# A change to a kernel

A Trainium2 kernel in Tile. Each change is traced through the code before it is run; then its result is given, and at the end why.

## The reference

~~~python
import jax, jax.numpy as jnp
from jax import lax
import numpy as np
D_MODEL = 1024
BATCH = 1
SEQ = 2048
DEPTH = 1
DEC_BATCH = 8
DEC_SEQ = 1
PAST_LEN = 512
PAGE_SIZE = 128
D_MIX = D_MODEL
D_ATT = D_MIX // 2
D_CHK = D_MIX - D_ATT
HEAD_DIM = 64
N_HEADS = D_ATT // HEAD_DIM
CHUNK = 128
CH_GROUP = 128
N_GROUPS = D_CHK // CH_GROUP
Q_BLOCK = 128
EPS = 1e-6
SCALE = HEAD_DIM ** -0.5
SPLIT_IDX = (D_ATT, 2 * D_ATT, 3 * D_ATT, 3 * D_ATT + N_HEADS, 4 * D_ATT + N_HEADS,
             4 * D_ATT + N_HEADS + D_CHK, 4 * D_ATT + N_HEADS + 2 * D_CHK)
D_IN = 4 * D_ATT + N_HEADS + 3 * D_CHK
kernel_name = 'hymba_fox_chunk_gmlp_decode_step'
def rms_norm(x, g):
    xf = x.astype(jnp.float32)
    y = xf * lax.rsqrt(jnp.mean(xf * xf, axis=-1, keepdims=True) + EPS)
    return (y * g.astype(jnp.float32)).astype(x.dtype)
def branch_inputs(x, g_norm, w_in, b_f, g_q, g_k, g_v):
    B, S, _ = x.shape
    h = rms_norm(x, g_norm)
    p = h @ w_in
    q, k, v, fz, za, u, gv, zc = jnp.split(p, SPLIT_IDX, axis=-1)
    q = rms_norm(q.reshape(B, S, N_HEADS, HEAD_DIM), g_q)
    k = rms_norm(k.reshape(B, S, N_HEADS, HEAD_DIM), g_k)
    v = v.reshape(B, S, N_HEADS, HEAD_DIM)
    logf = jax.nn.log_sigmoid((fz + b_f).astype(jnp.float32))
    u = u.reshape(B, S, N_GROUPS, CH_GROUP)
    gv = rms_norm(gv.reshape(B, S, N_GROUPS, CH_GROUP), g_v.reshape(N_GROUPS, CH_GROUP))
    return q, k, v, logf, za, u, gv, zc
def fox_prompt(q, k, v, logf):
    f32 = jnp.float32
    B, S, H, Dh = q.shape
    c = jnp.cumsum(logf, axis=1).transpose(0, 2, 1)
    kf = k.astype(f32)
    vf = v.astype(f32)
    qf = q.astype(f32)
    pos_k = jnp.arange(S)
    def block(i):
        start = i * Q_BLOCK
        qb = lax.dynamic_slice_in_dim(qf, start, Q_BLOCK, axis=1)
        cb = lax.dynamic_slice_in_dim(c, start, Q_BLOCK, axis=2)
        s = jnp.einsum('bqhd,bkhd->bhqk', qb, kf) * SCALE
        s = s + cb[:, :, :, None] - c[:, :, None, :]
        pos_q = start + jnp.arange(Q_BLOCK)
        s = jnp.where(pos_k[None, :] <= pos_q[:, None], s, -jnp.inf)
        pr = jax.nn.softmax(s, axis=-1)
        return jnp.einsum('bhqk,bkhd->bqhd', pr, vf)
    o = lax.map(block, jnp.arange(S // Q_BLOCK))
    return o.transpose(1, 0, 2, 3, 4).reshape(B, S, H, Dh)
def fox_sample(q, k, v, logf, k_past, v_past, logf_past):
    f32 = jnp.float32
    P = k_past.shape[1]
    T = q.shape[1]
    kk = jnp.concatenate([k_past.astype(f32), k.astype(f32)], axis=1)
    vv = jnp.concatenate([v_past.astype(f32), v.astype(f32)], axis=1)
    c = jnp.cumsum(jnp.concatenate([logf_past.astype(f32), logf], axis=1), axis=1).transpose(0, 2, 1)
    s = jnp.einsum('bqhd,bkhd->bhqk', q.astype(f32), kk) * SCALE
    s = s + c[:, :, P:, None] - c[:, :, None, :]
    mask = jnp.arange(P + T)[None, :] <= (P + jnp.arange(T))[:, None]
    s = jnp.where(mask, s, -jnp.inf)
    pr = jax.nn.softmax(s, axis=-1)
    return jnp.einsum('bhqk,bkhd->bqhd', pr, vv)
def chunk_mix(gv, w_s, b_s):
    B, S, G, C = gv.shape
    n = -(-S // CHUNK)
    vp = jnp.pad(gv, ((0, 0), (0, n * CHUNK - S), (0, 0), (0, 0))).reshape(B, n, CHUNK, G, C)
    w = w_s * jnp.tril(jnp.ones((CHUNK, CHUNK), w_s.dtype))
    s = jnp.einsum('gts,bnsgc->bntgc', w, vp) + b_s.T[None, None, :, :, None]
    return s.reshape(B, n * CHUNK, G, C)[:, :S]
def merge(x, attn, za, mix, u, zc, w_out):
    B, S, _ = x.shape
    a = attn.astype(x.dtype).reshape(B, S, D_ATT) * jax.nn.silu(za)
    m = (u * mix.astype(x.dtype)).reshape(B, S, D_CHK) * jax.nn.silu(zc)
    return x + jnp.concatenate([a, m], axis=-1) @ w_out
def setup_inputs(seed: int = 0) -> dict:
    key = jax.random.key(seed)
    ks = jax.random.split(key, 16)
    f32 = jnp.float32
    n_pages = PAST_LEN // PAGE_SIZE
    n_used = DEC_BATCH * n_pages
    n_phys = n_used + (n_used + 3) // 4
    nrm = jax.random.normal
    x_prompt = nrm(ks[0], (BATCH, SEQ, D_MODEL), f32)
    x_sample = nrm(ks[1], (DEC_BATCH, DEC_SEQ, D_MODEL), f32)
    cache_k = nrm(ks[2], (DEPTH, n_phys, PAGE_SIZE, N_HEADS, HEAD_DIM), f32)
    cache_v = nrm(ks[3], (DEPTH, n_phys, PAGE_SIZE, N_HEADS, HEAD_DIM), f32)
    cache_logf = jax.nn.log_sigmoid(3.0 + nrm(ks[4], (DEPTH, n_phys, PAGE_SIZE, N_HEADS), f32))
    page_table = jax.random.permutation(ks[5], n_phys)[:n_used].reshape(DEC_BATCH, n_pages).astype(jnp.int32)
    g_norm = 1.0 + 0.02 * nrm(ks[6], (DEPTH, D_MODEL), f32)
    w_in = nrm(ks[7], (DEPTH, D_MODEL, D_IN), f32) * D_MODEL ** -0.5
    b_f = 3.0 + 0.5 * nrm(ks[8], (DEPTH, N_HEADS), f32)
    g_q = 1.0 + 0.02 * nrm(ks[9], (DEPTH, HEAD_DIM), f32)
    g_k = 1.0 + 0.02 * nrm(ks[10], (DEPTH, HEAD_DIM), f32)
    g_v = 1.0 + 0.02 * nrm(ks[11], (DEPTH, D_CHK), f32)
    w_s = nrm(ks[12], (DEPTH, N_GROUPS, CHUNK, CHUNK), f32) * CHUNK ** -0.5
    b_s = 1.0 + 0.1 * nrm(ks[13], (DEPTH, N_GROUPS, CHUNK), f32)
    w_out = nrm(ks[14], (DEPTH, D_MIX, D_MODEL), f32) * D_MIX ** -0.5
    return {'x_prompt': x_prompt, 'x_sample': x_sample, 'cache_k': cache_k, 'cache_v': cache_v,
            'cache_logf': cache_logf, 'page_table': page_table, 'g_norm': g_norm, 'w_in': w_in,
            'b_f': b_f, 'g_q': g_q, 'g_k': g_k, 'g_v': g_v, 'w_s': w_s, 'b_s': b_s, 'w_out': w_out}
def reference(x_prompt, x_sample, cache_k, cache_v, cache_logf, page_table, g_norm, w_in,
              b_f, g_q, g_k, g_v, w_s, b_s, w_out):
    DB = x_sample.shape[0]
    P = page_table.shape[1] * PAGE_SIZE
    xp, xs = x_prompt, x_sample
    kp_l, vp_l, lp_l, ks_l, vs_l, ls_l, gs_l = [], [], [], [], [], [], []
    for l in range(DEPTH):
        q, k, v, logf, za, u, gv, zc = branch_inputs(xp, g_norm[l], w_in[l], b_f[l], g_q[l], g_k[l], g_v[l])
        attn = fox_prompt(q, k, v, logf)
        mix = chunk_mix(gv, w_s[l], b_s[l])
        xp = merge(xp, attn, za, mix, u, zc, w_out[l])
        kp_l.append(k); vp_l.append(v); lp_l.append(logf)
        q2, k2, v2, logf2, za2, u2, gv2, zc2 = branch_inputs(xs, g_norm[l], w_in[l], b_f[l], g_q[l], g_k[l], g_v[l])
        k_past = cache_k[l][page_table].reshape(DB, P, N_HEADS, HEAD_DIM)
        v_past = cache_v[l][page_table].reshape(DB, P, N_HEADS, HEAD_DIM)
        logf_past = cache_logf[l][page_table].reshape(DB, P, N_HEADS)
        attn2 = fox_sample(q2, k2, v2, logf2, k_past, v_past, logf_past)
        mix2 = chunk_mix(gv2, w_s[l], b_s[l])
        xs = merge(xs, attn2, za2, mix2, u2, zc2, w_out[l])
        ks_l.append(k2); vs_l.append(v2); ls_l.append(logf2); gs_l.append(gv2)
    k_prompt = jnp.stack(kp_l); v_prompt = jnp.stack(vp_l); logf_prompt = jnp.stack(lp_l)
    k_sample = jnp.stack(ks_l); v_sample = jnp.stack(vs_l); logf_sample = jnp.stack(ls_l)
    gv_sample = jnp.stack(gs_l)
    return (xp, xs, k_prompt, v_prompt, logf_prompt, k_sample, v_sample, logf_sample, gv_sample)
_drawn_inputs = setup_inputs
def setup_inputs(seed=0):
    import zlib
    import numpy as np
    out = dict(_drawn_inputs(seed))
    spreads = {}
    factors = {'cache_logf': 3.08, 'g_norm': 2.721, 'g_q': 25.047, 'g_v': 7.463}
    for name, (base, spread) in spreads.items():
        noise = np.random.default_rng([zlib.crc32(name.encode()), seed]).standard_normal(out[name].shape)
        drawn = base * np.exp(spread * noise) if base else spread * noise
        out[name] = __import__('jax').numpy.asarray(drawn.astype(out[name].dtype))
    for name, factor in factors.items():
        out[name] = (out[name] * factor).astype(out[name].dtype)
    return out
~~~

## The kernel

This version passes the check below. Parts that the changes do not touch are left out, as marked.

~~~python
from contextlib import ExitStack
import concourse.bass as bass
import concourse.tile as tile
from concourse import bass_utils, mybir
from concourse.masks import make_identity
from concourse._compat import with_exitstack
F32 = mybir.dt.float32
F32R = mybir.dt.float32r
BF16 = mybir.dt.bfloat16
I32 = mybir.dt.int32
AF = mybir.ActivationFunctionType
ALU = mybir.AluOpType
AX = mybir.AxisListType
PSUM = bass.MemoryType.PSUM
DRAM = bass.MemoryType.DRAM
P = 128
SEQ = 2048
D = 1024
KT = D // P
NT = SEQ // P
NH = 8
HD = 64
NG = 4
EPS = 1e-6
SCALE = HD ** -0.5
BIG = 1e30
DB = 8
NPG = 4
D_IN = 3592
OQ, OK, OV, OF = 0, 512, 1024, 1536
OZA, OU, OGV, OZC = 1544, 2056, 2568, 3080
NCP = 2
FILL = 0.85
LAG = 4600.0
AVLAG = 3
WK = 10
FGAP = 3000.0
NSC = 3
NTP = 2
NAV = 2
KB0 = (0, 4, 12, 24)
QCS = (0, 1, 2, 3)
POOLSUM = (1, 3)
MLEAD = 1.5
MOFF = 0.2
DEC = 7
@with_exitstack
def hymba_step(ctx, tc, x_prompt, x_sample, cache_k, cache_v, cache_logf, page_table, g_norm, w_in,
               b_f, g_q, g_k, g_v, w_s, b_s, w_out,
               y_prompt, y_sample, k_prompt, v_prompt, logf_prompt,
               k_sample, v_sample, logf_sample, gv_sample):
    nc = tc.nc
    n_phys = cache_k.shape[1]
    x = x_prompt[0]
    xs = x_sample.rearrange("b s d -> (b s) d")
    w = w_in[0]
    wo = w_out[0]
    y = y_prompt[0]
    ys = y_sample.rearrange("b s d -> (b s) d")
    k_out = k_prompt[0, 0].rearrange("s h d -> s (h d)")
    v_out = v_prompt[0, 0].rearrange("s h d -> s (h d)")
    lf_out = logf_prompt[0, 0]
    ks_out = k_sample[0].rearrange("b s h d -> (b s) (h d)")
    vs_out = v_sample[0].rearrange("b s h d -> (b s) (h d)")
    lfs_out = logf_sample[0].rearrange("b s h -> (b s) h")
    gvs_out = gv_sample[0].rearrange("b s g c -> (b s) (g c)")
    ck = cache_k[0].rearrange("n p h d -> n p (h d)")
    cv = cache_v[0].rearrange("n p h d -> n p (h d)")
    clf = cache_logf[0]
    const = ctx.enter_context(tc.tile_pool(name="const", bufs=1))
    big = ctx.enter_context(tc.tile_pool(name="big", bufs=16))
    med = ctx.enter_context(tc.tile_pool(name="med", bufs=11))
    wk = ctx.enter_context(tc.tile_pool(name="wk", bufs=WK))
    sm = ctx.enter_context(tc.tile_pool(name="sm", bufs=12))
    dr = ctx.enter_context(tc.tile_pool(name="dr", bufs=1, space=DRAM))
    cnt = [0]
    def tname(t):
        cnt[0] += 1
        return f"{t}_{cnt[0]}"
    def s8(dt=F32, t="s8"):
        return big.tile([P, 2048], dt, tag="s8", name=tname(t))
    def s4(dt=F32, t="s4"):
        return med.tile([P, D], dt, tag="s4", name=tname(t))
    def raw2():
        return med.tile([P, 512], F32, tag="raw", bufs=3, name=tname("raw"))
    def s2(dt=F32, t="s2"):
        return wk.tile([P, 512], dt, tag="t2", name=tname(t))
    def small(n):
        return sm.tile([P, 8], F32, tag="sm", name=tname("sm"))[:, :n]
    pool_of = {}
    def bank(tag, n=512):
        pool, bufs = pool_of[tag]
        return pool.tile([P, n], F32, tag=tag, bufs=bufs, name=tname(tag))
    class Pe:
        clock = 0.0
        waiting = []
    def pe(ns):
        Pe.clock += ns
    def later(ns, fn):
        Pe.waiting.append((Pe.clock + ns, len(Pe.waiting), fn))
    def pump(all_=False):
        while Pe.waiting and (all_ or Pe.waiting[0][0] <= Pe.clock):
            Pe.waiting.pop(0)[2]()
    def mm(out, lhsT, rhs, start, stop, ns):
        nc.tensor.matmul(out, lhsT, rhs, start=start, stop=stop)
        pe(ns)
    def transpose(out, in_, idn):
        nc.tensor.transpose(out, in_, idn)
        pe(109)
    ctx.enter_context(tc.manual_schedule(engines={mybir.EngineType.PE}))
    ident = const.tile([P, P], F32, name="ident")
    make_identity(nc, ident)
    identb = const.tile([P, P], BF16, name="identb")
    nc.vector.tensor_copy(identb, ident)
    maskf = s2(t="maskf")[:, :P]
    nc.gpsimd.memset(maskf, 0.0)
    nc.gpsimd.affine_select(maskf, maskf, pattern=[[-1, P]], compare_op=ALU.is_ge, fill=BIG,
                            base=0, channel_multiplier=1)
    maskb = const.tile([P, 2, P], BF16, name="maskb")
    nc.vector.tensor_copy(maskb[:, 0], maskf)
    maskg = s2(t="maskg")[:, :P]
    nc.gpsimd.memset(maskg, 0.0)
    nc.gpsimd.affine_select(maskg, maskg, pattern=[[1, P]], compare_op=ALU.is_ge, fill=BIG,
                            base=0, channel_multiplier=-1)
    nc.vector.tensor_copy(maskb[:, 1], maskg)
    mhalf = const.tile([P, 8], F32, name="mhalf")
    nc.gpsimd.memset(mhalf, -0.5)
    zero1 = const.tile([P, 1], F32, name="zero1")
    nc.gpsimd.memset(zero1, 0.0)
    pt_sb = const.tile([1, DB * NPG], I32, name="pt_sb")
    nc.gpsimd.dma_start(pt_sb, page_table.rearrange("b n -> (b n)").unsqueeze(0))
    gT = const.tile([P, KT], F32, name="gT")
    nc.scalar.dma_start(gT, g_norm[0].rearrange("(k p) -> p k", p=P), allow_slow_non_contiguous=True)
    gqk = const.tile([P, 2, HD], F32, name="gqk")
    nc.gpsimd.dma_start(gqk[:, 0], g_q[0].partition_broadcast(P))
    nc.gpsimd.dma_start(gqk[:, 1], g_k[0].partition_broadcast(P))
    nc.vector.tensor_scalar(gqk[:, 0], gqk[:, 0], -SCALE, None, op0=ALU.mult)
    bfb = const.tile([P, NH], F32, name="bfb")
    nc.gpsimd.dma_start(bfb, b_f[0].partition_broadcast(P))
    gvT = const.tile([P, NG], F32, name="gvT")
    nc.gpsimd.dma_start(gvT, g_v[0].rearrange("(g c) -> c g", g=NG), allow_slow_non_contiguous=True)
    bsb = const.tile([P, NG, P], F32, name="bsb")
    nc.gpsimd.dma_start(bsb.rearrange("p g t -> p (g t)"),
                        b_s[0].rearrange("g t -> (g t)").partition_broadcast(P))
    w00 = const.tile([DB, NG], F32, name="w00")
    nc.gpsimd.dma_start(w00, w_s[0][:, 0, 0].partition_broadcast(DB), allow_slow_non_contiguous=True)
    fz_all = const.tile([P, NT, NH], F32, name="fz_all")
    last = const.tile([NH, 4], F32, name="last")
    kbias = const.tile([P, NH, 40], F32, name="kbias")
    qref = const.tile([P, NH, 4], F32, name="qref")
    wst = s4(F32R, "wst").rearrange("s (g t) -> s g t", g=NG)
    hTs = const.tile([P, KT, 40], F32R, name="hTs")
    qk_hi = dr.tile([2 * 512, SEQ], F32, name="qk_hi")
    qk_lo = dr.tile([2 * 512, SEQ], F32, name="qk_lo")
    v_st = dr.tile([SEQ, NH, P], F32, name="v_st")
    mixT = dr.tile([512, SEQ], F32, name="mixT")
    mT = dr.tile([512, SEQ], F32, name="mT")
    zT = dr.tile([512, SEQ], F32, name="zT")
    aT = dr.tile([2, 512, SEQ], F32, name="aT")
    cT = dr.tile([NH, SEQ], F32, name="cT")
    rT = dr.tile([NH, SEQ], F32, name="rT")
    p_s = dr.tile([DB, D_IN], F32, name="p_s")
    q_s = dr.tile([DB, 512], F32, name="q_s")
    ones_d = dr.tile([2, SEQ], F32, name="ones_d")
    mrow = dr.tile([NH, 2, SEQ], F32, name="mrow")
    lastd = dr.tile([NH, 4], F32, name="lastd")
    tiny = dr.tile([3, DB, NH], F32, name="tiny")
    def rstd_of(ss, n, rows, inv_n):
        r = small(n)[:rows]
        nc.gpsimd.tensor_scalar(r, ss, inv_n, EPS, op0=ALU.mult, op1=ALU.add)
        nc.gpsimd.tensor_tensor(r, r, mhalf[:rows, :n], op=ALU.pow)
        return r
    def split(hi, lo, src, eng):
        if eng == "act":
            nc.scalar.copy(hi, src)
        else:
            nc.gpsimd.tensor_scalar(hi, src, 1.0, 0.0, op0=ALU.mult, op1=ALU.add)
        nc.vector.tensor_tensor(lo, src, hi.bitcast(F32), op=ALU.subtract)
    def split_weights(hi, lo, src, g, eng):
        if eng == "act":
            nc.scalar.activation(hi, src, AF.Copy, scale=g)
        else:
            nc.gpsimd.tensor_scalar(hi, src, g, 0.0, op0=ALU.mult, op1=ALU.add)
        nc.vector.scalar_tensor_tensor(lo, src, g, hi.bitcast(F32), op0=ALU.mult, op1=ALU.subtract)
    def log_sigmoid(out, z, rows, n):
        a, b, c, e = (s2(t="lsig")[:rows, :n] for _ in range(4))
        nc.vector.tensor_scalar(a, z, -1.0, None, op0=ALU.mult)
        nc.vector.tensor_tensor(a, a, z, op=ALU.min)
        nc.scalar.activation(e, a, AF.Exp, bias=zero1[:rows])
        nc.vector.tensor_scalar(b, e, 2.0, None, op0=ALU.add)
        nc.vector.reciprocal(b, b)
        nc.vector.tensor_tensor(b, b, e, op=ALU.mult)
        nc.vector.tensor_tensor(a, b, b, op=ALU.mult)
        nc.vector.tensor_scalar(c, a, 1.0 / 17.0, None, op0=ALU.mult)
        for k in range(15, 1, -2):
            nc.vector.scalar_tensor_tensor(c, c, 1.0 / k, a, op0=ALU.add, op1=ALU.mult)
        nc.vector.tensor_scalar(b, b, 2.0, None, op0=ALU.mult)
        nc.vector.scalar_tensor_tensor(c, c, 1.0, b, op0=ALU.add, op1=ALU.mult)
        nc.vector.scalar_tensor_tensor(out, z, 0.0, c, op0=ALU.min, op1=ALU.subtract)
    def load_unit(segs, raws=None):
        n = sum(m for _, m in segs)
        out = []
        for k in range(KT):
# ... lines 204 to 210 left out
            split_weights(hi[:, k % 2], lo[:, k % 2], raw, gT[:, k:k + 1], "pool" if k % 2 else "act")
            out.append((hi[:, k % 2], lo[:, k % 2]))
        return out
    hT = []
    def norm_tile(xa, xv, rows=P):
        nc.sync.dma_start(xv, xa)
        junk = wk.tile([P, D], BF16, tag="t2", name=tname("junk"))[:rows]
        ss = small(1)[:rows]
        nc.scalar.activation(junk, xv, AF.Square, bias=zero1[:rows], accum_out=ss)
        r = rstd_of(ss, 1, rows, 1.0 / D)
        nc.vector.tensor_scalar(xv, xv, r, None, op0=ALU.mult)
        return xv
    xpair = {}
    def norm_prompt(i):
        if i < NT - 2:
            if i % 2 == 0:
                xpair[i // 2] = s8(t="xp")
            xv = xpair[i // 2][:, (i % 2) * D:(i % 2 + 1) * D]
        else:
            xv = s4(t="xt")
        return norm_tile(x[i * P:(i + 1) * P], xv)
    def turn_tile(i, hv):
        c, j = i // 2, i % 2
        if j == 0:
            hT.append(tuple(s8(F32R, t).rearrange("p (k t) -> p k t", k=KT) for t in ("hh", "hl")))
        hi, lo = hT[c]
        for b in range(2):
            pt = bank("tp")
            for k in range(4):
                kk = 4 * b + k
                transpose(pt[:, k * P:(k + 1) * P], hv[:, kk * P:(kk + 1) * P], ident)
            p3 = pt.rearrange("p (k t) -> p k t", k=4)
            sl = (slice(None), slice(4 * b, 4 * b + 4), slice(j * P, (j + 1) * P))
            split(hi[sl], lo[sl], p3, "act")
    def turn_sample(hv):
        pt = bank("tp")
        for k in range(KT):
            transpose(pt[:, k * DB:(k + 1) * DB], hv[:, k * P:(k + 1) * P], ident[:DB, :DB])
        p3 = pt[:, :KT * DB].rearrange("p (k t) -> p k t", k=KT)
        nc.vector.memset(hTs.bitcast(F32), 0.0)
        split(hTs[:, :, 0:DB], hTs[:, :, 32:32 + DB], p3, "act")
    def tok_products(unit, n, i):
        hi, lo = hT[i // 2]
        t = slice((i % 2) * P, (i % 2 + 1) * P)
        po = bank("acc")
        for k in range(KT):
            wh, wl = unit[k]
            mm(po[:, :n], hi[:, k, t], wh, k == 0, False, n * 0.422)
            mm(po[:, :n], hi[:, k, t], wl, False, False, n * 0.422)
            mm(po[:, :n], lo[:, k, t], wh, False, k == KT - 1, n * 0.422)
            pump()
        return po
    def sample_products(unit, n, segs):
        po = bank("acc")
        for k in range(KT):
            wh, wl = unit[k]
# ... lines 267 to 276 left out
    def normed(src, n, width, rows=P):
        sq = s2(t="sq")[:rows, :n * width]
        nc.scalar.activation(sq, src, AF.Square, bias=zero1[:rows])
        ss = small(n)[:rows]
        nc.vector.tensor_reduce(ss, sq.rearrange("p (n d) -> p n d", n=n), axis=AX.X, op=ALU.add)
        r = rstd_of(ss, n, rows, 1.0 / width)
        o = s2(t="nrm")[:rows]
        ov = o[:, :n * width].rearrange("p (n d) -> p n d", n=n)
        nc.vector.tensor_tensor(ov, src.rearrange("p (n d) -> p n d", n=n),
                                r.unsqueeze(2).to_broadcast([rows, n, width]), op=ALU.mult)
        return o, ov
    def mul_g(ov, a, b, gap, width, rows=P):
        nc.vector.tensor_tensor(ov[:, a:b], ov[:, a:b], gap.unsqueeze(1).to_broadcast([rows, b - a, width]),
                                op=ALU.mult)
    def qkv_tile(u, unit, i):
        po = tok_products(unit, 392 if u == 3 else 384, i)
        t0 = i * P
        hs = list(range(6 * u, 6 * u + 6))
        nq = len([h for h in hs if h < 8])
        nk = len([h for h in hs if 8 <= h < 16])
        nv = len([h for h in hs if h >= 16])
        m = nq + nk
        if m:
# ... lines 300 to 308 left out
            def turn():
                pt = bank("tp")
                for j in range(m // 2):
                    transpose(pt[:, j * P:(j + 1) * P], o[:, j * P:(j + 1) * P], ident)
                hi, lo = s2(F32R, "qkh")[:, :cols], s2(F32R, "qkl")[:, :cols]
                split(hi, lo, pt[:, :cols], "act")
                for src, dst in ((hi, qk_hi), (lo, qk_lo)):
                    nc.sync.dma_start(dst[f0:f0 + cols, t0:t0 + P].rearrange("(j p) t -> p j t", p=P),
                                      src.rearrange("p (j t) -> p j t", t=P).bitcast(F32))
            later(LAG, turn)
        if nv:
            c0 = m * HD
# ... lines 321 to 332 left out
    def gv_tile(unit, i):
        po = tok_products(unit, 512, i)
        o, ov = normed(po, NG, P)
        hi, lo = s2(F32R, "gvh"), s2(F32R, "gvl")
        split(hi, lo, o, "pool")
        def mix():
            mx = s2(t="mx")
            mx3 = mx.rearrange("c (g t) -> c g t", g=NG)
            for b in range(2):
                pm = bank("pm").rearrange("c (g t) -> c g t", g=2)
                for g2 in range(2):
                    g = 2 * b + g2
# ... lines 345 to 352 left out
            nc.sync.dma_start(mixT[:, i * P:(i + 1) * P].rearrange("(g c) t -> c g t", c=P), mx3)
        later(LAG, mix)
    def feat_steps(po, unit, f0, cp):
        for cc in range(2):
            hi, lo = hT[2 * cp + cc]
            pv = po[:, cc * 256:(cc + 1) * 256]
            for k in range(KT):
                wh, wl = unit[k]
                a, b = wh[:, f0:f0 + P], wl[:, f0:f0 + P]
                mm(pv, a, hi[:, k], k == 0, False, 109)
                mm(pv, a, lo[:, k], False, False, 109)
                mm(pv, b, hi[:, k], False, k == KT - 1, 109)
                yield 327
    def run_steps(g):
        for _ in g:
            pump()
    def twice_silu(po):
        th, sz = s2(t="th"), s2(t="sz")
        nc.scalar.activation(th, po, AF.Tanh, bias=zero1, scale=0.5)
        nc.vector.scalar_tensor_tensor(sz, th, 1.0, po, op0=ALU.add, op1=ALU.mult)
        return sz
    def cols_of(t, f, cp):
        return t[f * P:(f + 1) * P, cp * 512:(cp + 1) * 512]
    def u_steps(unit, f0, f, cp, tag):
        mx = s2(t="mxu")
        nc.sync.dma_start(mx, cols_of(mixT, f, cp))
        po = bank(tag)
        yield from feat_steps(po, unit, f0, cp)
        nc.vector.scalar_tensor_tensor(mx, mx, 0.5, po, op0=ALU.mult, op1=ALU.mult)
        return mx
    def zc_steps(unit, f0, f, cp, tag, mx):
        po = bank(tag)
        yield from feat_steps(po, unit, f0, cp)
        sz = twice_silu(po)
        nc.gpsimd.tensor_tensor(mx, mx, sz, op=ALU.mult)
        nc.sync.dma_start(cols_of(mT, f, cp), mx)
    def za_steps(unit, f0, f, cp, tag):
        po = bank(tag)
        yield from feat_steps(po, unit, f0, cp)
        nc.sync.dma_start(cols_of(zT, f, cp), twice_silu(po))
    def uz_steps(uu, fu, uc, fc, f, cp, tag):
        mx = yield from u_steps(uu, fu, f, cp, tag)
        yield from zc_steps(uc, fc, f, cp, tag, mx)
    def gates():
# ... lines 397 to 406 left out
        def turn():
            for b in range(4):
                pt = bank("tp")
                for j in range(4):
                    transpose(pt[:NH, j * P:(j + 1) * P], lf3[:, 4 * b + j], ident)
                lT, cs = s2(t="lT")[:NH], s2(t="cs")[:NH]
                nc.scalar.copy(lT, pt[:NH])
# ... lines 414 to 416 left out
                nc.sync.dma_start(cT[:, b * 512:(b + 1) * 512], cs)
                css.append(cs)
            later(8000, turn_back)
        def turn_back():
            nc.sync.dma_start(lastd, last)
            nc.vector.memset(qref, 0.0)
            nc.sync.dma_start(qref[:, :, 1:4], lastd[:, 0:3].partition_broadcast(P),
                              allow_slow_non_contiguous=True)
            pt = bank("tp")
            for n in range(NT):
                transpose(pt[:, n * NH:(n + 1) * NH], css[n // 4][:, (n % 4) * P:(n % 4 + 1) * P], ident[:NH, :NH])
            cK = pt[:, :NT * NH].rearrange("p (n h) -> p h n", h=NH)
            for c in range(4):
                o, n = KB0[c], 4 * c + 4
                nc.vector.tensor_tensor(kbias[:, :, o:o + n], qref[:, :, c:c + 1].to_broadcast([P, NH, n]),
                                        cK[:, :, :n], op=ALU.subtract)
        later(8000, turn)
    B = DB
    BH = DB * NH
    am_s = dr.tile([B, D], F32, name="am_s")
    z_s = dr.tile([B, 512], F32, name="z_s")
    o_s = dr.tile([B, 512], F32, name="o_s")
    def silu2(z):
        th = s2(t="th")[:B]
        nc.scalar.activation(th, z, AF.Tanh, bias=zero1[:B], scale=0.5)
        nc.vector.scalar_tensor_tensor(th, th, 1.0, z, op0=ALU.add, op1=ALU.mult)
        return th
    def from_ps(o, n=512):
        t = s2(t="ps")[:B, :n]
        nc.sync.dma_start(t, p_s[:, o:o + n])
        return t
# ... lines 448 to 462 left out
    def decode_qk():
        nc.sync.dma_start(vs_out, p_s[:, OV:OV + 512])
        qk = []
        for (gi, o) in ((0, OQ), (1, OK)):
            t, ov = normed(from_ps(o), NH, HD, rows=B)
            mul_g(ov, 0, NH, gqk[:B, gi], HD, rows=B)
            qk.append(t)
        qn, kn = qk
        nc.sync.dma_start(ks_out, kn)
# ... lines 472 to 474 left out
        sself = small(NH)[:B]
        nc.vector.tensor_reduce(sself, t.rearrange("p (n d) -> p n d", n=NH), axis=AX.X, op=ALU.add)
        nc.sync.dma_start(tiny[1], sself)
        fz2 = from_ps(OF, NH)
# ... lines 479 to 482 left out
        nc.sync.dma_start(tiny[0], lf2)
    dmas = [None, None]
    def page_loads(b, half, jobs):
        prev = dmas.pop(0)
        for g in range(2):
            at = pt_sb[0:1, b * NPG + 2 * half + g:b * NPG + 2 * half + g + 1]
            with (tc.issue_after(prev.ins) if prev is not None else ExitStack()):
                reg = nc.sync.value_load(at, min_val=0, max_val=n_phys - 1)
            for src, dst in jobs:
                ins = nc.sync.dma_start(dst(g), src[bass.ds(reg, 1)].rearrange("o p f -> (o p) f"))
        dmas.append(ins)
    def decode_attention():
        keep = s4(t="keep")
        lfp, sc, prT = (keep[:, i * NPG * BH:(i + 1) * NPG * BH].rearrange("p (n m) -> p n m", n=NPG)
                        for i in range(3))
        for b in range(B):
            qb = s2(t="qb")
            nc.sync.dma_start(qb, q_s[b].partition_broadcast(P))
            for half in range(2):
                kb = s4(t="kb")
                page_loads(b, half, [(ck, lambda g: kb[:, g * 512:(g + 1) * 512]),
                                     (clf, lambda g: lfp[:, 2 * half + g, b * NH:(b + 1) * NH])])
                k3 = kb.rearrange("p (g f) -> p g f", g=2)
                nc.gpsimd.tensor_tensor(k3, k3, qb.unsqueeze(1).to_broadcast([P, 2, 512]), op=ALU.mult)
                nc.vector.tensor_reduce(sc[:, 2 * half:2 * half + 2, b * NH:(b + 1) * NH],
                                        kb.rearrange("p (g n d) -> p g n d", g=2, n=NH), axis=AX.X, op=ALU.add)
                yield
        yield
        run_av(0)
        one, lfT, cc = (s2(t=t)[:BH] for t in ("one", "lfT", "cc"))
        nc.vector.memset(one, 1.0)
        pt = bank("tp")
        for g in range(NPG):
            transpose(pt[:BH, g * P:(g + 1) * P], lfp[:, g], ident)
        nc.scalar.copy(lfT, pt[:BH])
        nc.vector.tensor_tensor_scan(cc, one, lfT, 0.0, op0=ALU.mult, op1=ALU.add)
        pt = bank("tp")
        for g in range(NPG):
            transpose(pt[:BH, g * P:(g + 1) * P], sc[:, g], ident)
        lg = s2(t="lg")[:BH]
        nc.vector.tensor_tensor(lg, cc, pt[:BH], op=ALU.add)
# ... lines 524 to 527 left out
        nc.vector.tensor_tensor(own[:, 0:1], own[:, 0:1], cc[:, 511:512], op=ALU.add)
        nc.vector.tensor_reduce(own[:, 2:3], lg, axis=AX.X, op=ALU.min)
        nc.vector.tensor_tensor(own[:, 2:3], own[:, 2:3], own[:, 0:1], op=ALU.min)
        nc.scalar.activation(lg, lg, AF.Exp, bias=own[:, 2:3], scale=-1.0, accum_out=own[:, 3:4])
        nc.scalar.activation(own[:, 4:5], own[:, 0:1], AF.Exp, bias=own[:, 2:3], scale=-1.0)
        nc.vector.tensor_tensor(own[:, 5:6], own[:, 3:4], own[:, 4:5], op=ALU.add)
        nc.vector.reciprocal(own[:, 6:7], own[:, 5:6])
        nc.vector.tensor_scalar(lg, lg, own[:, 6:7], None, op0=ALU.mult)
        nc.vector.tensor_tensor(own[:, 7:8], own[:, 4:5], own[:, 6:7], op=ALU.mult)
        nc.sync.dma_start(tiny[2].rearrange("b (h o) -> (b h) o", o=1), own[:, 7:8])
        yield
        yield
        run_av(0)
        pt = bank("tp")
        for g in range(NPG):
            transpose(pt[:, g * BH:(g + 1) * BH], lg[:, g * P:(g + 1) * P], ident[:BH, :BH])
        nc.scalar.copy(prT, pt[:, :NPG * BH].rearrange("p (n m) -> p n m", n=NPG))
        onef, oner = keep[:, 768:776], const.tile([P, 8], F32R, name="oner")
# ... lines 546 to 548 left out
        for b in range(B):
            vbs = []
            for half in range(2):
                vb = s4(t="vb")
                page_loads(b, half, [(cv, lambda g: vb[:, g * 512:(g + 1) * 512])])
                v4 = vb.rearrange("p (g n d) -> p g n d", g=2, n=NH)
                pr = prT[:, 2 * half:2 * half + 2, b * NH:(b + 1) * NH]
                nc.gpsimd.tensor_tensor(v4, v4, pr.unsqueeze(3).to_broadcast([P, 2, NH, HD]), op=ALU.mult)
                nc.gpsimd.tensor_tensor(vb[:, :512], vb[:, :512], vb[:, 512:], op=ALU.add)
                vbs.append(vb[:, :512])
                yield
            nc.gpsimd.tensor_tensor(vbs[0], vbs[0], vbs[1], op=ALU.add)
            hi, lo = s2(F32R, "vh"), s2(F32R, "vl")
            split(hi, lo, vbs[0], "pool")
            def summed(b=b, hi=hi, lo=lo):
                po = bank("tp")
                mm(po[:8], oner, hi, True, False, 216)
                mm(po[:8], oner, lo, False, True, 216)
                t = s2(t="ob")[:1]
                nc.scalar.copy(t, po[:1])
                nc.sync.dma_start(o_s[b:b + 1], t)
            later(8000, summed)
    def decode_out():
        am = s4(t="am")[:B]
# ... lines 573 to 585 left out
    def out_sample(am):
        pt = bank("tp")
        for k in range(KT):
            transpose(pt[:, k * B:(k + 1) * B], am[:, k * P:(k + 1) * P], ident[:B, :B])
        p3 = pt[:, :KT * B].rearrange("p (k t) -> p k t", k=KT)
        amT = s2(F32R, "amTs")[:, :KT * 40].rearrange("p (k t) -> p k t", k=KT)
# ... lines 592 to 596 left out
        for f in range(2):
            po = bank("acc")
            for k in range(KT):
                wh, wl = (t[:, f * 512:(f + 1) * 512] for t in wo_hl[k])
# ... lines 601 to 608 left out
    SEGS = [[(0, 384)], [(384, 384)], [(768, 384)], [(1152, 392)],
            [(OGV, 512)], [(OU, 256), (OZC, 256)], [(OU + 256, 256), (OZC + 256, 256)], [(OZA, 512)]]
    WID = [sum(m for _, m in s) for s in SEGS]
    order = [3, 0, 1, 2, 4, 5, 6, 7]
    with ExitStack() as p1:
        psa = p1.enter_context(tc.tile_pool(name="psa", bufs=2, space=PSUM, reuse_waits="tile"))
        pool_of.update(acc=(psa, 4), tp=(psa, 2), pm=(psa, 2))
        normd = {0: norm_prompt(0)}
        raws = [s8(t="wraw") for _ in range(2)]
# ... lines 618 to 625 left out
        def mix_weights():
            wsp = bank("tp")
            for g in range(NG):
                transpose(wsp[:, g * P:(g + 1) * P], wsr[:, g * P:(g + 1) * P], ident)
            wsp3 = wsp.rearrange("s (g t) -> s g t", g=NG)
            split(wst[:, :, :P], wst[:, :, P:], wsp3, "act")
        for pos, u in enumerate(order):
            unit = units.pop(u)
            nxt = order[pos + 1] if pos + 1 < len(order) else None
            if u <= 4:
                for i in range(NT):
                    if pos == 0:
                        if i == 0:
                            turn_tile(0, normd.pop(0))
                        if i + 2 < NT:
                            normd[i + 2] = norm_prompt(i + 2)
                        elif i + 2 == NT:
                            normd["s"] = norm_tile(xs, s4(t="xt")[:DB], DB)
                        if i + 1 < NT:
                            turn_tile(i + 1, normd.pop(i + 1))
                        else:
                            turn_sample(normd.pop("s"))
                        if i == 3:
                            mix_weights()
                    if u <= 3:
                        qkv_tile(u, unit, i)
                    else:
                        gv_tile(unit, i)
                    if i == (NT - 1 if pos == 0 else 7) and nxt is not None:
                        units[nxt] = load_unit(SEGS[nxt])
                sample_products(unit, WID[u], SEGS[u])
                if u == 3:
                    gates()
            else:
                sample_products(unit, WID[u], SEGS[u])
                for cp in range(NCP):
                    if u < 7:
                        for f in range(2):
                            run_steps(uz_steps(unit, f * P, unit, 256 + f * P, 2 * (u - 5) + f, cp, "acc"))
                    else:
                        for f in range(4):
                            run_steps(za_steps(unit, f * P, f, cp, "acc"))
                    if cp == 0 and u != 6:
                        (decode_qk if u == 5 else decode_gate)()
                    if cp == 1 and nxt is not None:
                        units[nxt] = load_unit(SEGS[nxt])
        pump(all_=True)
    p2 = ctx.enter_context(ExitStack())
    psb = p2.enter_context(tc.tile_pool(name="psb", bufs=1, space=PSUM, reuse_waits="tile"))
    pool_of.update(sc=(psb, NSC), tp=(psb, NTP), av=(psb, NAV), fl=(psb, 1))
    def fill_weights(o):
        hi, lo = (s4(F32R, t).rearrange("p (k f) -> p k f", k=KT) for t in ("fh", "fl"))
        for half in range(2):
            raw = raw2().rearrange("p (k f) -> p k f", k=4)
            nc.sync.dma_start(raw, w[half * 512:(half + 1) * 512, o:o + P].rearrange("(k p) f -> p k f", p=P))
            for k in range(4):
                kk = 4 * half + k
                nc.gpsimd.tensor_scalar(raw[:, k], raw[:, k], gT[:, kk:kk + 1], 0.0, op0=ALU.mult, op1=ALU.add)
            sl = slice(4 * half, 4 * half + 4)
            nc.gpsimd.tensor_scalar(hi[:, sl], raw, 1.0, 0.0, op0=ALU.mult, op1=ALU.add)
            nc.gpsimd.tensor_tensor(lo[:, sl], raw, hi[:, sl].bitcast(F32), op=ALU.subtract)
        return [(hi[:, k], lo[:, k]) for k in range(KT)]
    def filler():
        jobs = [(o + f * P, f) for f in range(4) for o in (OZA, OU, OZC)] if NCP < 4 else []
        nxt = fill_weights(jobs[0][0]) if jobs else None
        mxs = {}
        for n, (o, f) in enumerate(jobs):
            unit = nxt
            if n + 1 < len(jobs):
                nxt = fill_weights(jobs[n + 1][0])
            for cp in range(NCP, 4):
# ... lines 697 to 700 left out
                else:
                    yield from zc_steps(unit, 0, f, cp, "fl", mxs.pop(cp))
                yield 0
    fgen = filler()
    debt, hold = [0.0], [0.0]
    def fill(ns):
        debt[0] += ns
        while debt[0] > 0 and Pe.clock >= hold[0]:
            got = next(fgen, None)
            if got is None:
                return
            if got == 0:
                hold[0] = Pe.clock + FGAP
            debt[0] -= got
    def load_head(h):
        k1, nb, k2, vst = s8(F32R, "k1"), s8(t="nb"), s8(F32R, "k2"), s8(F32R, "vst")
        b = 512 + h * HD
        nc.sync.dma_start(k1[:HD].bitcast(F32), qk_hi[b:b + HD])
        nc.sync.dma_start(k1[HD:].bitcast(F32), qk_lo[b:b + HD])
        q1 = load_hi(h, 0)
        nc.sync.dma_start(nb, cT[h].partition_broadcast(P))
        nc.sync.dma_start(k2[:HD].bitcast(F32), qk_hi[b:b + HD])
        nc.sync.dma_start(k2[HD:HD + 2].bitcast(F32), ones_d)
        v3 = vst.rearrange("p (n e) -> p n e", e=P)
        nc.sync.dma_start(v3.bitcast(F32), v_st[:, h].rearrange("(n p) e -> p n e", p=P))
        return dict(h=h, k1=k1, k2=k2, nb=nb, vst=v3, q1=q1)
    def pieces(nk):
        n = (nk + 511) // 512
        if nk % n == 0 and (nk // n) % 2 == 0 and nk // n >= 256:
            return [(a * (nk // n), nk // n) for a in range(n)]
        return [(a * 512, min(512, nk - a * 512)) for a in range(n)]
    def load_queries(h, c):
        t = s4(F32R, "q2")
        a, cs = h * HD, slice(c * 512, (c + 1) * 512)
        nc.sync.dma_start(t[:HD, :512].bitcast(F32), qk_hi[a:a + HD, cs])
        nc.sync.dma_start(t[HD:, :512].bitcast(F32), qk_hi[a:a + HD, cs])
        nc.sync.dma_start(t[:HD, 512:].bitcast(F32), qk_lo[a:a + HD, cs])
        nc.sync.dma_start(t[HD:HD + 2, 512:].bitcast(F32), mrow[h, :, cs])
        return t
    def load_hi(h, c):
        t = s4(F32R, "q1")
        a, cs = h * HD, slice(c * 1024, (c + 1) * 1024)
        nc.sync.dma_start(t[:HD].bitcast(F32), qk_hi[a:a + HD, cs])
        nc.sync.dma_start(t[HD:].bitcast(F32), qk_hi[a:a + HD, cs])
        return t
    def maxima(hd):
        h = hd["h"]
        mn = sm.tile([P, NT], F32, tag="mn", bufs=2, name=tname("mn"))
        for c in range(2):
            q = hd["q1"]
            if c == 0:
                hd["q1"] = load_hi(h, 1)
            for i in range(8 * c, 8 * c + 8):
                part = small(4)
                cut = pieces((i + 1) * P)
                for n, (c0, m) in enumerate(cut):
                    sp = bank("tp")[:, :m]
                    end = n == len(cut) - 1
                    mm(sp, q[:, (i % 8) * P:(i % 8 + 1) * P], hd["k1"][:, c0:c0 + m], True, not end, max(m, 256) * 0.422)
                    if end:
                        mm(sp[:, m - P:], identb, maskb[:, 0], False, True, 56)
                    nc.vector.tensor_tensor_reduce(out=sp, in0=sp, in1=hd["nb"][:, c0:c0 + m], scale=1.0,
                                                   scalar=(3.0e38 if n == 0 else part[:, n - 1:n]),
                                                   op0=ALU.add, op1=ALU.min,
                                                   accum_out=mn[:, i:i + 1] if end else part[:, n:n + 1])
                    yield m * 0.422
        md = sm.tile([P, NT], F32, tag="md", bufs=2, name=tname("md"))
        mx = sm.tile([P, 2, NT], F32R, tag="mx", bufs=2, name=tname("mx"))
        nc.gpsimd.tensor_tensor(md.rearrange("p (c n) -> p c n", c=4), qref[:, h].unsqueeze(2).to_broadcast([P, 4, 4]),
                                mn.rearrange("p (c n) -> p c n", c=4), op=ALU.subtract)
        nc.gpsimd.tensor_scalar(mx[:, 0], md, 1.0, 0.0, op0=ALU.mult, op1=ALU.add)
        nc.gpsimd.tensor_tensor(mx[:, 1], md, mx[:, 0].bitcast(F32), op=ALU.subtract)
        def turn():
            pt = bank("tp")
            transpose(pt[:2 * NT, :P], mx.rearrange("p r n -> p (r n)").bitcast(F32), ident)
            t = s2(t="mt")[:2 * NT, :P]
            nc.scalar.copy(t, pt[:2 * NT, :P])
            nc.sync.dma_start(mrow[h].rearrange("r (n p) -> (r n) p", p=P), t)
        later(2500, turn)
    avq = []
    def run_av(keep):
        while len(avq) > keep:
            avq.pop(0)()
    def values(hd):
        h = hd["h"]
        pump(all_=True)
        rs = sm.tile([P, NT], F32, tag="rs", bufs=2, name=tname("rs"))
        nxt = load_queries(h, QCS[0])
        for at, c in enumerate(QCS):
            q = nxt
            if at < 3:
                nxt = load_queries(h, QCS[at + 1])
            acc = aux[:, (at % 2) * 512:(at % 2 + 1) * 512]
            st = {}
            for kt in range(4 * c + 4):
                n0 = max(0, kt - 4 * c) * P
                ns = max(512 - n0, 256) * 0.422
                sp = bank("sc")
                ks = slice(kt * P, (kt + 1) * P)
                mm(sp[:, n0:], hd["k1"][:, ks], q[:, n0:512], True, False, ns)
                if kt >= 4 * c:
                    mm(sp[:, n0:n0 + P], identb, maskb[:, 1], False, False, 56)
                mm(sp[:, n0:], hd["k2"][:HD + 2, ks], q[:HD + 2, 512 + n0:], False, True, ns)
                p = acc if kt == 0 else s2(t="p")
                nc.scalar.activation(p[:, n0:], sp[:, n0:], AF.Exp, bias=kbias[:, h, KB0[c] + kt:KB0[c] + kt + 1], scale=-1.0)
                hi, lo = s2(F32R, "ph"), s2(F32R, "pl")
                split(hi[:, n0:], lo[:, n0:], p[:, n0:], "act")
                if kt > 0:
                    (nc.gpsimd if c in POOLSUM else nc.vector).tensor_tensor(acc[:, n0:], acc[:, n0:], p[:, n0:], op=ALU.add)
                def step(kt=kt, hi=hi, lo=lo, n0=n0, ns=ns, acc=acc, c=c, st=st):
                    if kt == 0:
                        st["av"] = bank("av")
                    av, fin = st["av"], kt == 4 * c + 3
                    mm(av[:, n0:], hd["vst"][:, kt], hi[:, n0:], kt == 0, False, ns)
                    mm(av[:, n0:], hd["vst"][:, kt], lo[:, n0:], False, fin, ns)
                    if fin:
                        t = s2(t="at")
                        nc.scalar.copy(t, av)
                        for e in range(2):
                            o = h * HD
                            nc.sync.dma_start(aT[e, o:o + HD, c * 512:(c + 1) * 512], t[e * HD:(e + 1) * HD])
                        pt = bank("tp")
                        for j in range(4):
                            transpose(pt[:, j * P:(j + 1) * P], acc[:, j * P:(j + 1) * P], ident)
                        nc.vector.tensor_reduce(rs[:, 4 * c:4 * c + 4], pt.rearrange("p (j k) -> p j k", j=4),
                                                axis=AX.X, op=ALU.add)
                avq.append(step)
                c0 = Pe.clock
                run_av(AVLAG)
                yield 2 * ns + Pe.clock - c0
        def done():
            nc.vector.reciprocal(rs, rs)
            pt = bank("tp")
            transpose(pt[:NT, :P], rs, ident)
            t = s2(t="rt")[:NT, :P]
            nc.scalar.copy(t, pt[:NT, :P])
            nc.sync.dma_start(rT[h].rearrange("(n p) -> n p", p=P), t)
        avq.append(lambda: later(2000, done))
    MT = 17408 * 0.422
    VT = 17408 * 0.422 * 4
    tiles = [0]
    def merge(vg, mg, ratio):
        vdone = mdone = 0.0
        while vg or mg:
            if mg and (not vg or mdone / MT <= (vdone / VT - MOFF) * MLEAD):
                c = next(mg, None)
                if c is None:
                    mg = None
                    continue
                mdone += c
            else:
                c = next(vg, None)
                if c is None:
                    vg = None
                    continue
                vdone += c
                tiles[0] += 1
                if tiles[0] % DEC == 0:
                    next(dgen, None)
            fill(c * ratio)
            pump()
    heads = {0: load_head(0)}
    aux = s8(t="aux")
    dgen = decode_attention()
    merge(None, maxima(heads[0]), 2.0)
    for h in range(NH):
        hd = heads.pop(h)
        if h + 1 < NH:
            heads[h + 1] = load_head(h + 1)
        merge(values(hd), maxima(heads[h + 1]) if h + 1 < NH else None, FILL)
    run_av(0)
    pump(all_=True)
    hold[0] = 0.0
    while next(fgen, None) is not None:
        pass
    p2.close()
    psc = ctx.enter_context(tc.tile_pool(name="psc", bufs=1, space=PSUM, reuse_waits="tile"))
    pool_of.update(acc=(psc, 5), tp=(psc, 3))
    wo_hl = []
    for k in range(KT):
        if k < 7:
            t = s8(F32R, "wo")
            hi, lo = t[:, :D], t[:, D:]
        else:
            hi, lo = s4(F32R, "woh"), s4(F32R, "wol")
        for b in range(2):
            raw = raw2()
            nc.sync.dma_start(raw, wo[k * P:(k + 1) * P, b * 512:(b + 1) * 512])
            split(hi[:, b * 512:(b + 1) * 512], lo[:, b * 512:(b + 1) * 512], raw, "pool" if b else "act")
        wo_hl.append((hi, lo))
    def rows_of(t, t0):
        return t[:, t0:t0 + P].rearrange("(k p) t -> p k t", p=P)
    def out_tile(i):
# ... lines 894 to 909 left out
        hi, lo = (s4(F32R, t).rearrange("p (k t) -> p k t", k=KT) for t in ("amh", "aml"))
        split(hi[:, 4:], lo[:, 4:], m4, "act")
        split(hi[:, :4], lo[:, :4], a4, "act")
        for f in range(2):
            fs = slice(f * 512, (f + 1) * 512)
            po = bank("acc")
            for n, k in enumerate((4, 5, 6, 7, 0, 1, 2, 3)):
                wh, wl = wo_hl[k]
# ... lines 918 to 925 left out
    for i, g in enumerate(outs):
# ... lines 927 to 931 left out
        if i == 13:
            next(gs, None)
_INS = ['x_prompt', 'x_sample', 'cache_k', 'cache_v', 'cache_logf', 'page_table', 'g_norm', 'w_in',
        'b_f', 'g_q', 'g_k', 'g_v', 'w_s', 'b_s', 'w_out']
_OUTS = [((1, 2048, 1024), 'float32'), ((8, 1, 1024), 'float32'), ((1, 1, 2048, 8, 64), 'float32'),
         ((1, 1, 2048, 8, 64), 'float32'), ((1, 1, 2048, 8), 'float32'), ((1, 8, 1, 8, 64), 'float32'),
         ((1, 8, 1, 8, 64), 'float32'), ((1, 8, 1, 8), 'float32'), ((1, 8, 1, 4, 128), 'float32')]
def kernel(**inputs):
# ... lines 940 to 946 left out
    for name in _INS:
        a = _np.ascontiguousarray(inputs[name])
        arrays[f"in_{name}_dram"] = a
        args.append(nc.dram_tensor(f"in_{name}_dram", a.shape, _mybir.dt.from_np(a.dtype), kind="ExternalInput").ap())
    for i, (shape, dtype) in enumerate(_OUTS):
        dt = _mybir.dt.from_np(_np.dtype(dtype))
        args.append(nc.dram_tensor(f"out_{i}_dram", shape, dt, kind="ExternalOutput").ap())
    with _tile.TileContext(nc, schedule_with_timeline_sim=True) as tc:
        hymba_step(tc, *args)
    r = _run(nc, [arrays], core_ids=[0])
    return tuple(r.results[0][f"out_{i}_dram"] for i in range(len(_OUTS)))
~~~

## The check

Each version is built for the chip and then run in the instruction-level simulator with its race detector on. The run must end, and the outputs must be finite and agree with the reference within bounds. A version can fail by a data race, a semaphore race, a deadlock, NaN or inf, wrong values, a read of memory that it has not written, or a refusal by the build. The simulator fills memory that was never written with NaN and refuses most reads of bytes that still belong to an earlier tile. Tile gives a tile its slot at its first write; tiles of one tag take their slots in the order in which the code first writes them, while other ready work may be reordered; a deadlock over slots is found when the kernel is built.

## Change 1, to the kernel above

~~~diff
--- before.py
+++ after.py
@@ -30,7 +30,7 @@
 OQ, OK, OV, OF = 0, 512, 1024, 1536
 OZA, OU, OGV, OZC = 1544, 2056, 2568, 3080
 NCP = 2
-FILL = 0.85
+FILL = 0.42
 LAG = 4600.0
 AVLAG = 3
 WK = 10
@@ -43,6 +43,7 @@
 POOLSUM = (1, 3)
 MLEAD = 1.5
 MOFF = 0.2
+ACLAG = 4000.0
 DEC = 7
 @with_exitstack
 def hymba_step(ctx, tc, x_prompt, x_sample, cache_k, cache_v, cache_logf, page_table, g_norm, w_in,
@@ -94,10 +95,13 @@
     class Pe:
         clock = 0.0
         waiting = []
+        given = 0
     def pe(ns):
         Pe.clock += ns
     def later(ns, fn):
-        Pe.waiting.append((Pe.clock + ns, len(Pe.waiting), fn))
+        Pe.given += 1
+        Pe.waiting.append((Pe.clock + ns, Pe.given, fn))
+        Pe.waiting.sort(key=lambda w_: w_[:2])
     def pump(all_=False):
         while Pe.waiting and (all_ or Pe.waiting[0][0] <= Pe.clock):
             Pe.waiting.pop(0)[2]()
@@ -781,6 +785,10 @@
     def run_av(keep):
         while len(avq) > keep:
             avq.pop(0)()
+    due = {}
+    def flush(slot, fn=None):
+        if slot in due and fn in (None, due[slot]):
+            due.pop(slot)()
     def values(hd):
         h = hd["h"]
         pump(all_=True)
@@ -801,13 +809,15 @@
                 if kt >= 4 * c:
                     mm(sp[:, n0:n0 + P], identb, maskb[:, 1], False, False, 56)
                 mm(sp[:, n0:], hd["k2"][:HD + 2, ks], q[:HD + 2, 512 + n0:], False, True, ns)
+                if kt == 0:
+                    flush(at % 2)
                 p = acc if kt == 0 else s2(t="p")
                 nc.scalar.activation(p[:, n0:], sp[:, n0:], AF.Exp, bias=kbias[:, h, KB0[c] + kt:KB0[c] + kt + 1], scale=-1.0)
                 hi, lo = s2(F32R, "ph"), s2(F32R, "pl")
                 split(hi[:, n0:], lo[:, n0:], p[:, n0:], "act")
                 if kt > 0:
                     (nc.gpsimd if c in POOLSUM else nc.vector).tensor_tensor(acc[:, n0:], acc[:, n0:], p[:, n0:], op=ALU.add)
-                def step(kt=kt, hi=hi, lo=lo, n0=n0, ns=ns, acc=acc, c=c, st=st):
+                def step(kt=kt, hi=hi, lo=lo, n0=n0, ns=ns, acc=acc, c=c, st=st, at=at):
                     if kt == 0:
                         st["av"] = bank("av")
                     av, fin = st["av"], kt == 4 * c + 3
@@ -819,11 +829,14 @@
                         for e in range(2):
                             o = h * HD
                             nc.sync.dma_start(aT[e, o:o + HD, c * 512:(c + 1) * 512], t[e * HD:(e + 1) * HD])
-                        pt = bank("tp")
-                        for j in range(4):
-                            transpose(pt[:, j * P:(j + 1) * P], acc[:, j * P:(j + 1) * P], ident)
-                        nc.vector.tensor_reduce(rs[:, 4 * c:4 * c + 4], pt.rearrange("p (j k) -> p j k", j=4),
-                                                axis=AX.X, op=ALU.add)
+                        def add_up():
+                            pt = bank("tp")
+                            for j in range(4):
+                                transpose(pt[:, j * P:(j + 1) * P], acc[:, j * P:(j + 1) * P], ident)
+                            nc.vector.tensor_reduce(rs[:, 4 * c:4 * c + 4], pt.rearrange("p (j k) -> p j k", j=4),
+                                                    axis=AX.X, op=ALU.add)
+                        due[at % 2] = add_up
+                        later(ACLAG, lambda: flush(at % 2, add_up))
                 avq.append(step)
                 c0 = Pe.clock
                 run_av(AVLAG)
@@ -835,7 +848,7 @@
             t = s2(t="rt")[:NT, :P]
             nc.scalar.copy(t, pt[:NT, :P])
             nc.sync.dma_start(rT[h].rearrange("(n p) -> n p", p=P), t)
-        avq.append(lambda: later(2000, done))
+        avq.append(lambda: later(ACLAG + 3000, done))
     MT = 17408 * 0.422
     VT = 17408 * 0.422 * 4
     tiles = [0]
~~~

### Trace

1. Hunks in order.
 - `FILL = 0.42`: filler pacing. It touches how long the `fh`/`fl` tiles (tag `s4`), the `mxu` tiles (tag `t2`) and `hT[4..7]` (tag `s8`) stay live.
 - `ACLAG = 4000.0`: a new constant.
 - `Pe.given` and the sort in `later`: `Pe.waiting` becomes ordered by due time.
 - `due` and `flush`: a dict keyed by aux half.
 - `flush(at % 2)` at `kt == 0`, before the Exp that writes `acc`.
 - `step` gains `at=at`.
 - The four transposes and the `rs` reduce move into `add_up`, run later (one `tp` bank).
 - `done` is delayed to `ACLAG + 3000`.

2. Sort, phase 1. Does anything rely on FIFO order? The entries are the `LAG` turns and mixes (constant lag, so sorted order equals FIFO) and the 8000 entries of `gates`. `gates` is called after u=3, whose heads 18..23 have nq = nk = 0, so no qkv turn is pending. In u=0 a tile costs 24 × 384 × 0.422 = 3889 ns. The first qkv turn is due near T+8.5k, after `turn` at T+8k. `turn` makes 16 transposes (1.7k), so `turn_back` is due near T+18k, and the third tile's turn falls close to it. If that turn now goes first, `t2` holds 4 `cs`, 2 `nrm`, `qkh`, `qkl` and perhaps one `sq`: 9 of 10, and the last ones leave through a DMA or VectorE without PE help. Parts of `gates` and `qkv_tile` are left out. `pump(all_=True)` loops until empty, so entries added inside it also run. This closes.

3. Sort, phase 2. The maxima `turn` (2500) must be emitted before `load_queries` reads `mrow`. `values` begins with `pump(all_=True)` and only then calls `load_queries`. `summed` (8000) no longer holds up shorter entries. Its `o_s` is read only by later work; `pump(all_=True)` before `p2.close()` emits it at the latest. The sort key `w_[:2]` is unique through `given`, so no functions are compared.

4. `due`: can an entry be overwritten, or `flush` run before `add_up` exists? AVLAG = 3.
 - at=0 (c=0, 4 trips): the fin step is popped at at=1, kt=2. It sets `due[0]`; the next `flush(0)` is at at=2, kt=0, after at=1's 8 trips.
 - at=1: fin pops at at=2, kt=2; `flush(1)` is at at=3, kt=0.
 - at=2: fin pops at at=3, kt=2; `flush(0)` is at the next head's at=0, kt=0. Normally the timer has fired, or the opening `pump(all_=True)` has.
 - at=3: kt 13, 14, 15 and the `done` lambda remain. The next head's kt=0 makes five entries and pops 13 and 14; kt=1 pops 15 (fin) and sets `due[1]`; kt=2 pops `done`. `flush(1)` comes at at=1, kt=0, after fin.
 `run_av(0)` in the decode only moves fins earlier. No overwrite occurs.

5. Double run or a stale timer? The timer calls `flush(at % 2, add_up)`; the test `fn in (None, due[slot])` fails if that function was already popped or replaced. With `fn=None` it runs whatever is present. Each `add_up` therefore runs exactly once. `at`, `c` and `acc` are bound as `step` defaults, and `rs` belongs to that head's generator, so a call made during the next head still names the old `rs`.

6. Does the next block overwrite `acc` before the transposes read it? The next writer of the half is the `nc.scalar.activation(p[:, n0:], ...)` with `p = acc`, emitted right after `flush(at % 2)`. The read precedes it in code order, so Tile makes the write wait. Conversely the last `acc` add, kt = 4c+3, is emitted before its step is even appended, so the transposes see the full sum.

7. `done` against `add_up`: is `rs` complete? Fin c=3 queues its timer at T+4000. `done` is popped from `avq` no earlier and is due at T'+7000, T' ≥ T. Sorted order runs `add_up` first, also in `pump(all_=True)`. Under the old FIFO this would equally hold. For head 7, `run_av(0)` then `pump(all_=True)` gives the same order. Tag `rs` has 2 slots: `rs(h)` stays live about 7000 ns into head h+1, and `rs(h+2)` is first written more than a head later.

8. PSUM: `add_up` takes a `tp` bank (NTP = 2). `maxima` finishes matmul, mask and reduce before each `yield`, so no half-used `tp` bank is left open when `add_up` is emitted. Its reduce on VectorE needs no PE work, so the bank frees. At `kt == 0` the transposes sit on PE after the sc matmuls; they need only an `acc` whose adds come from earlier tiles. VectorE reading one PSUM input is within the Trainium skill's limit.

9. `FILL`: how long does filler now live? 12 jobs × 2 cp × 16 × 327 = 125.6 µs. Head 0's maxima pays about 14.7 µs; a head is about 36.7 µs, giving 15.4 µs at 0.42 against 31.2 µs before. Filler thus ends near head 7 instead of 3 to 4, overlapping the decode's value loop, which starts at dgen call 21 (tile 147, head 3.7).

10. `s4` (11 slots) in that overlap: filler 4, `q1` 2, `q2` 2, `keep` 1, `vb` 2 (`vbs[0]` waits for `vbs[1]`). The sum is 11. Is a twelfth needed? `wst` is last used in the phase 1 mixes; on job change the older unit's matmuls are already emitted; `q2` of a finished block has no later reader. So code-order liveness is exactly 11: it fits with nothing spare.

11. `s8` (16): `hT[4..7]` 8, current head's k1, k2, vst 3, next head 4, aux 1: 16; the current `nb` died with its maxima. At a head change the old `vst` lives until kt=1's `run_av`, so one load waits. PE reaches those steps without it, since the new maxima start only after `MOFF` = 0.2. Filler already spanned such head changes before, so its length adds nothing here.

12. `t2` (10): held long are `mxu` 2 and `vh`/`vl` 2, now possibly together. Six remain for p, ph, pl. Three pending steps hold 6, so p(n) waits for av(n-3). PE order has sc(n) before it, and its bank (NSC = 3) needs only exp(n-3). Then pl(n) waits for av(n-2), behind sc(n+1), whose bank needs exp(n-2): done. The chain runs even with 3 slots. For `th`/`sz`: both wait for av(n-2), and the next `fl` matmul comes only after `FGAP` 3000 ns of PE clock, some three tiles later. Pairs of `vh`/`vl` are 14 tiles apart, normally beyond the 8000 of `summed`. No cycle appears.

13. Leftover filler: `while next(fgen, None) is not None` drains it before `p2.close()`, `yield 0` is not None, and filler queues nothing with `later`. `mT` and `zT` are thus written before the output phase. The decode gets 320/7 = 45 calls, independent of `FILL`, and needs about 36.

14. Weighing: ordering, single execution and values all close. The riskiest new access is the deferred read of `acc` by `add_up`, closed by `flush(at % 2)` ahead of the Exp. The remaining risk is a slot deadlock through the longer filler, where `s4` counts exactly 11. The forecast is a pass.

Verdict before the run: it passes the check (chance of passing: 86 in 100).

### Result

The version passed the check.

## Why change 1 passed

A near version produced NaN or inf:

~~~text
NonfiniteError: tp_1415_8028 has 307 nonfinite elements, 14.990234375%
~~~

From that version to this one:

~~~diff
--- before.py
+++ after.py
@@ -786,4 +786,8 @@
         while len(avq) > keep:
             avq.pop(0)()
+    due = {}
+    def flush(slot, fn=None):
+        if slot in due and fn in (None, due[slot]):
+            due.pop(slot)()
     def values(hd):
         h = hd["h"]
@@ -806,4 +810,6 @@
                     mm(sp[:, n0:n0 + P], identb, maskb[:, 1], False, False, 56)
                 mm(sp[:, n0:], hd["k2"][:HD + 2, ks], q[:HD + 2, 512 + n0:], False, True, ns)
+                if kt == 0:
+                    flush(at % 2)
                 p = acc if kt == 0 else s2(t="p")
                 nc.scalar.activation(p[:, n0:], sp[:, n0:], AF.Exp, bias=kbias[:, h, KB0[c] + kt:KB0[c] + kt + 1], scale=-1.0)
@@ -812,5 +818,5 @@
                 if kt > 0:
                     (nc.gpsimd if c in POOLSUM else nc.vector).tensor_tensor(acc[:, n0:], acc[:, n0:], p[:, n0:], op=ALU.add)
-                def step(kt=kt, hi=hi, lo=lo, n0=n0, ns=ns, acc=acc, c=c, st=st):
+                def step(kt=kt, hi=hi, lo=lo, n0=n0, ns=ns, acc=acc, c=c, st=st, at=at):
                     if kt == 0:
                         st["av"] = bank("av")
@@ -830,5 +836,6 @@
                             nc.vector.tensor_reduce(rs[:, 4 * c:4 * c + 4], pt.rearrange("p (j k) -> p j k", j=4),
                                                     axis=AX.X, op=ALU.add)
-                        later(ACLAG, add_up)
+                        due[at % 2] = add_up
+                        later(ACLAG, lambda: flush(at % 2, add_up))
                 avq.append(step)
                 c0 = Pe.clock
~~~

The place most easily broken is the half of `aux` shared by block `at` and block `at + 2`, the next head's blocks included. `add_up` reads `acc` late. Emission order decides what it reads, because Tile tracks dependencies in code order. `flush(at % 2)` at `kt == 0` emits it before the Exp that overwrites the half.

The near version has only `later(ACLAG, add_up)`. Take the last block (c = 3, half 1). Its fin pops in the next head at `at = 0`, `kt = 1`. Up to the last `pump()` before the next write of half 1 (`at = 1`, `kt = 0`) PE is charged about 432 + 112 for two score tiles and 432 for one value step, some 976 ns, or on average about 1.4 µs with filler at 0.42. That is far below 4000. `maxima` is still held back by `MOFF`. So `add_up` then sums the next head's partial block.

The message fits: 307 is 14.990234375% of 2048, the 16 × 128 of `transpose(pt[:NT, :P], rs, ident)` in `done`, and below the 512 values of the four `rs` columns of c = 3. Likely, foreign sums that underflowed to zero became inf in `nc.vector.reciprocal(rs, rs)`.

The rule comes from the code. The original kernel was protected by transposing inside the fin step.

On a chip. No chip run of this version is shown, and a pass in the simulator leaves that open.

The trace in hindsight. The forecast was right. Step 6 decided it: the flush stands before the Exp that writes `acc`. Step 4 supplied the trips, fin of at=3 at the next head's kt=1 and `flush(1)` at at=1, kt=0, which recount correctly. It did not compute that the timer alone misses there (about 976 ns of values work against 4000), so the flush reads as insurance when it carries every head change. Steps 9 to 12 recount: 125.6 µs of filler, 15.4 µs per head, 11 `s4` tiles, 16 `s8` tiles. The pass settles their doubt about a slot deadlock at build. Steps 2, 3, 9 and 13 rest partly on left-out lines of `gates`, `qkv_tile`, `filler` and the decode parts.

To carry over. When a read of a reused buffer is deferred by a timer, compute the time to the next write of that buffer at every boundary, the change of head included, and look for a line that forces the read out before that write.
